# A change to a kernel

A Trainium2 kernel in raw Bass. Each change is traced through the code before it is run; then its result is given, and at the end why.

## The inputs

From the reference program:

~~~python
D_MODEL = 1024
BATCH = 1
SEQ = 1024
DEPTH = 2
D_MIX = D_MODEL
DN_HEADS = 4
DN_DK = 128
DN_DV = 128
DN_CONV = 4
DN_CHUNK = 64
DN_WIDTH = DN_HEADS * DN_DV
DN_KEY_WIDTH = DN_HEADS * DN_DK
GLA_HEADS = 4
GLA_DK = 64
GLA_DV = 128
GLA_GATE_RANK = 16
GLA_TAU = 16.0
GLA_CHUNK = 16
GLA_WIDTH = GLA_HEADS * GLA_DV
GLA_KEY_WIDTH = GLA_HEADS * GLA_DK
IN_SIZES = (DN_KEY_WIDTH, DN_KEY_WIDTH, DN_WIDTH,
            DN_WIDTH,
            DN_HEADS, DN_HEADS,
            GLA_KEY_WIDTH, GLA_KEY_WIDTH, GLA_WIDTH,
            GLA_WIDTH,
            GLA_GATE_RANK)
D_IN_PROJ = 3 * 512 + 512 + 4 + 4 + 256 + 256 + 512 + 512 + 16
DEEPNORM_ALPHA = (2.0 * DEPTH) ** 0.25
DEEPNORM_BETA = (8.0 * DEPTH) ** -0.25
NORM_EPS = 1e-6
GRID_W = 64
N_HEADS = 16
HEAD_DIM = D_MODEL // N_HEADS
NA_ROWS = 8
NA_COLS = 16
NA_QCOLS = NA_COLS
NA_KCOLS = 2 * NA_COLS
GQA_KV_HEADS = 4
GQA_GROUP = N_HEADS // GQA_KV_HEADS
Q_BLOCK = 128
ROPE_THETA = 10000.0
N_GROUPS = 4
TOP_K = 2
def setup_inputs(seed=0):
    out = dict(first_inputs(seed))
    for name, value in second_inputs(seed + 1).items():
        if name != "x":
            out[name + "_2"] = value
    return out
def setup_inputs(seed=0):
    import zlib
    import numpy as np
    out = dict(_drawn_inputs(seed))
    spreads = {}
    factors = {'gla_gate_b': 3.873,
     'dn_norm_g': 7.421,
     'gla_norm_g': 6.919,
     'ada_b_2': 4.082,
     'na_rpb_2': 8.0,
     'gqa_q_norm_2': 33.707,
     'gqa_k_norm_2': 28.215,
     'moe_b_group_2': 8.0,
     'moe_b_expert_2': 6.409}
    for name, (base, spread) in spreads.items():
        noise = np.random.default_rng([zlib.crc32(name.encode()), seed]).standard_normal(out[name].shape)
        drawn = base * np.exp(spread * noise) if base else spread * noise
        out[name] = __import__('jax').numpy.asarray(drawn.astype(out[name].dtype))
    for name, factor in factors.items():
        out[name] = (out[name] * factor).astype(out[name].dtype)
    return out
~~~

## The kernel

This version passes the check below. Parts that the changes do not touch are left out, as marked.

~~~python
import itertools
import numpy as np
import concourse.bass as bass
from concourse import mybir
F32 = mybir.dt.float32
I32 = mybir.dt.int32
ALU = mybir.AluOpType
ACT = mybir.ActivationFunctionType
AX = mybir.AxisListType
P = 128
SEQ = 1024
D = 1024
NT = SEQ // P
NK = D // P
# ... lines 15 to 18 left out
DN_HEADS, GLA_HEADS, DN_DK, GLA_DK, GLA_DV, RANK = 4, 4, 128, 64, 128, 16
# ... lines 20 to 27 left out
LEVELS = [1, 2, 4, 8, 16, 32, 64]
# ... lines 29 to 65 left out
class Steps:
    def __init__(self, engine, semaphore):
        self.engine, self.semaphore, self.count = engine, semaphore, 0
    def settle(self, instruction):
        self.count += 1
        instruction.then_inc(self.semaphore, 1)
        self.engine.wait_ge(self.semaphore, self.count)
def make_memory(nc):
    def sb(name, shape, dt=F32):
        return nc.alloc_sbuf_tensor("sb_" + name, shape, dt)
    m = Places()
    m.sem = {name: nc.alloc_semaphore(name) for name in SEMAPHORES}
# ... lines 78 to 80 left out
    m.pool_dma = [{name: nc.alloc_semaphore(f"{name}_{l}") for name in
# ... lines 82 to 84 left out
    m.ps = nc.alloc_psum_tensor("ps", [P, 8, HALF], F32)
# ... lines 86 to 89 left out
    m.work = sb("work", [P, 20 * SEQ])
    return m
def ident(m, n=P):
    return m.const[0:n, K_IDENT:K_IDENT + n]
def ones(m, rows=P):
    return m.const[0:rows, K_ONES:K_ONES + P]
def banks(m, b, rows=P):
    return m.ps[0:rows, b:b + 2, :].rearrange("p b n -> p (b n)")
def chunks(ap):
    return ap.rearrange("p (c n) -> p c n", n=P)
def spread(ap, n):
    return ap.unsqueeze(2).to_broadcast([ap.shape[0], ap.shape[1], n])
def each_chunk(ap, c=NT):
    return ap.unsqueeze(1).to_broadcast([ap.shape[0], c, ap.shape[1]])
# ... lines 104 to 118 left out
def load_columns(engine, dst, w, column, n, semaphore):
    engine.dma_start(dst, w[:, bass.ds(column, n)].rearrange("(k p) n -> p k n", p=P)).then_inc(semaphore, 16)
def more_memory(nc, m):
    def sb(name, shape, dt=F32):
        return nc.alloc_sbuf_tensor("sb_" + name, shape, dt)
    m.rows = sb("rows", [P, SEQ])
    m.a_log, m.dt_bias = sb("a_log", [36, 1]), sb("dt_bias", [36, 1])
    m.gate_w2 = sb("gate_w2", [64 + RANK, GLA_HEADS * GLA_DK])
    m.g_dram = nc.dram_tensor("scratch_g", [DEPTH, 8, SEQ], F32, kind="Internal").ap()
    m.x_dram = nc.dram_tensor("scratch_x", [SEQ, D], F32, kind="Internal").ap()
    m.one, m.eps6, m.eps5 = sb("one", [P, 1]), sb("eps6", [P, 1]), sb("eps5", [P, 1])
    m.conv, m.G_col, m.beta_col = sb("conv", [P, 52]), sb("G_col", [P, 4, NT]), sb("beta_col", [P, 4, NT])
    m.dn_g, m.gla_g, m.gate_b = m.conv[:, 48:49], m.conv[:, 49:50], m.conv[:, 50:52]
    m.cols, m.cols2 = sb("cols", [P, 64]), sb("cols2", [P, 64])
    m.stats, m.moments = sb("stats", [P, 2, 2, 6]), sb("moments", [P, NT, 2])
# ... lines 134 to 142 stand in the diff
    m.acc_dram = nc.dram_tensor("scratch_acc", [DEPTH, 6, P, D], F32, kind="Internal").ap()
    m.state, m.c_cols = sb("state", [P, 2, P]), sb("c_cols", [P, NK])
    m.v_tok = sb("v_tok", [P, 2, NT * HD])
def constants_stage(nc, m):
# ... lines 147 to 153 left out
DELTA, GATED = "delta", "gated"
# ... lines 155 to 162 left out
MOD_PAIRS = (0, 1, 2, 3, 4, 6)
# ... lines 164 to 167 left out
def piece_places():
    place, used = {}, {6: 0, 7: 0}
    for job, kind in enumerate(JOBS):
        for name, bank in DELTA_PIECES if kind == DELTA else GATED_PIECES:
# ... lines 172 to 175 left out
    for _ in range(n):
# ... lines 177 to 181 left out
def halves(ap):
    return [ap[:, half * HALF:(half + 1) * HALF] for half in range(2)]
SUB = P // 2
def diagonal(ap, block):
    rows = slice(block * SUB, (block + 1) * SUB)
# ... lines 187 to 192 left out
def hybrid_buffers(m):
    b = Places()
    unit = [m.work[:, n * SEQ:(n + 1) * SEQ] for n in range(20)]
# ... lines 196 to 199 left out
    b.X, b.XT, b.BT, b.T1 = unit[15], unit[16], unit[17:19], unit[19]
# ... lines 201 to 223 left out
ACT_SLOTS = {None: MOD_SLOTS, DELTA: {2: "k0", 3: "k1", 4: "decay", 5: "q1", 6: "squares", "u": "v1", "a0": "root", "a3": "z0", "end": "z1"},
             GATED: {2: "gate", 3: "k1", 4: "q0", 5: "q1", 6: "zA1", "u": "zB0", "a0": "zB1", "a2": "vA0", "a4": "vA1",
                     "a6": "vB0", "end": "vB1"}}
FIRST_GATED_SLOTS = {1: "k0", **ACT_SLOTS[GATED]}
DVE_SLOTS = {DELTA: {3: "k", 5: "q", "u": "v", "b1": "norm_k", "a2": "norm_q", "a3": "kk0", "a4": "kk1", "b4": "v_tok0",
                     "a5": "v_tok1", "a6": "k_tok0", "b6": "k_tok1", "a7": "qk0", "end": "qk1"},
             GATED: {0: "gate1", 1: "gate", 3: "B"}, None: {}}
POOL_SLOTS = {DELTA: {2: "difference", 3: "least", 5: "beta", 6: "upper"}, GATED: {}, None: {}}
def hybrid_stage(nc, m, l, a):
    s, b, place = m.sem, hybrid_buffers(m), piece_places()
# ... lines 234 to 240 left out
    convolved, silued, squared, rooted, normed = (s[f"signal_{n}"] for n in range(20, 25))
    least, decayed = s["signal_25"], s["signal_26"]
    xt_first, first_turned, x_first = s["signal_28"], s["signal_29"], s["signal_30"]
    b_ready, t_ready, t_copied, p_ready, x_ready, inverted, x_turned, xt_ready = (s[f"signal_{n}"] for n in range(31, 39))
# ... lines 245 to 263 left out
        bank, n = place[job, name]
# ... lines 265 to 267 left out
        bank, n = place[job, name]
# ... lines 269 to 273 left out
    with nc.Block() as block:
        @block.sync
        def _(sp):
# ... lines 277 to 321 left out
            for job, kind in enumerate(JOBS[1:], 1):
                before = job - 1
                pairs = iter(range(len(MOD_PAIRS) * (job - 2), len(MOD_PAIRS) * (job - 1)) if job >= 2 else ())
# ... lines 325 to 360 left out
        def _(pe):
# ... lines 362 to 509 left out
            def norm_sums(job):
                first = norms_before[job]
# ... lines 512 to 698 left out
        def _(act):
# ... lines 700 to 790 left out
            def norm_roots(job):
                first = norms_before[job]
# ... lines 793 to 800 left out
            def delta_body(j, work):
                slot = FIRST_GATED_SLOTS if kind_after(j) == GATED else ACT_SLOTS[kind_after(j)]
# ... lines 803 to 836 left out
            def gated_body(j, work):
                slot = ACT_SLOTS[kind_after(j)]
# ... lines 839 to 884 left out
            first = prologue(0)
# ... lines 886 to 894 left out
        def _(pool):
# ... lines 896 to 928 left out
            for j, kind in enumerate(JOBS):
                if kind == DELTA:
                    work, slot = prologue(j + 1), POOL_SLOTS[kind_after(j)]
# ... lines 932 to 947 left out
        def _(dve):
# ... lines 949 to 1024 left out
            def mix(job):
                first, g = norms_before[job], job - DN_HEADS
# ... lines 1027 to 1046 left out
            def delta_body(j, work):
                slot = DVE_SLOTS[kind_after(j)]
# ... lines 1049 to 1083 left out
            def gated_body(j, work):
                slot = DVE_SLOTS[kind_after(j)]
                g = j - DN_HEADS
                B, q, k = b.g_B[g], b.g_q[g], b.g_k[g]
                def exponent(n):
                    size = 2 * LEVELS[n]
                    blocks = B.rearrange("p (b n) -> p b n", n=size)
                    middle = blocks[:, :, LEVELS[n] - 1:LEVELS[n]].to_broadcast([P, SEQ // size, size])
# ... lines 1092 to 1097 left out
                def take(i, half):
                    n = 2 * i + half
                    column = K_LEVEL + (i - 1) * P if i else K_IDENT
                    mask = m.const[:, column:column + P].bitcast(I32).unsqueeze(1).to_broadcast([P, 4, P])
                    dve.wait_ge(a_ready, 16 * g + n + 1)
                    for head in range(2):
                        if n >= 2:
                            dve.wait_ge(a_taken, 32 * g + 2 * (n - 2) + head + 1)
                        dve.copy_predicated(chunks(halves(b.attn[head])[half]), mask,
                                            chunks(m.ps[:, 2 * (n % 3) + head, :])).then_inc(a_taken, 1)
# ... lines 1108 to 1165 left out
            first = prologue(0)
# ... lines 1167 to 1180 left out
    for dst, src in rows:
# ... lines 1182 to 1186 left out
def out_stage(nc, m, ln_g, ln_b, eps, gate=None, modulate=None, x_store=None, background=None, begun=0):
    s = m.sem
    unit = [m.work[:, n * SEQ:(n + 1) * SEQ] for n in range(20)]
    g_row, b_row, gate_row, scale_row, shift_row = unit[0:5]
# ... lines 1191 to 1193 left out
    order = (0, 4, 1, 5, 2, 6, 3, 7) if begun else range(NT)
# ... lines 1195 to 1197 left out
    with nc.Block() as block:
# ... lines 1199 to 1208 left out
        def _(pe):
# ... lines 1210 to 1219 left out
            for n, t in enumerate(order):
                if n >= 3:
                    pe.wait_ge(y_taken, n - 2)
                first = 0 if t == 0 else begun if t in part_of else 0
# ... lines 1224 to 1258 left out
        def _(dve):
            dve.memset(unit[14], 0.0).then_inc(s["dve_done"], 1)
            if gate is not None:
                dve.wait_ge(gate_loaded, 16)
                dve.tensor_scalar(gate_row, gate_row, 1.0, None, ALU.add).then_inc(gate_ready, 1)
                dve.wait_ge(gate_ready, 1)
            for n, t in enumerate(order):
# ... lines 1266 to 1270 left out
                if gate is not None:
                    dve.tensor_tensor(y[n % 2], y_t, gate_row, ALU.mult).then_inc(y_gated, 1)
# ... lines 1273 to 1288 left out
                dve.scalar_tensor_tensor(x, x, m.moments[:, t, 0:1], g_row, ALU.subtract, ALU.mult).then_inc(centred, 1)
# ... lines 1290 to 1304 left out
GRID = 64
NA_RHO = 14
def relative_bias(sp, m, a):
    s = m.sem
    rows = m.work[0:120, 14 * SEQ:14 * SEQ + 2 * P].rearrange("p (j n) -> p j n", j=2)
# ... lines 1310 to 1313 left out
    with sp.Fori(0, GRID) as i:
        dst = m.bias_dram[bass.ds((GRID - 1) - i, 1), :, :]
        sp.dma_start(dst.rearrange("a (j p) k -> p (a j) k", p=120),
                     rows[:, :, bass.ds(i, GRID)]).then_inc(s["stored"], 16)
    sp.wait_ge(s["stored"], 16 * GRID)
# ... lines 1319 to 1328 stand in the diff
    return min(max(2 * t - 4, 0), 8), 9 if 2 <= t <= 5 else 8
def neighbourhood_stage(nc, m, a):
    s = m.sem
    loaded = s["loaded_a"], s["loaded_b"], s["loaded_c"]
# ... lines 1333 to 1335 left out
    pairs, count = D // P, NA_STEPS
    w = [m.work[:, j * SEQ:(j + 1) * SEQ].rearrange("p (k n) -> p k n", k=NK) for j in range(3)]
    q, kT, v = ([m.work[:, (3 + 2 * j + n) * SEQ:(4 + 2 * j + n) * SEQ] for n in range(2)] for j in range(3))
    at = [9 * SEQ]
    def take(n):
        at[0] += n
        return m.work[:, at[0] - n:at[0]]
# ... lines 1343 to 1355 left out
    with nc.Block() as block:
        @block.sync
        def _(sp):
# ... lines 1359 to 1377 left out
            sp.wait_ge(projected, PIECES * pairs)
            load_out_weights(sp, m, a["na_w_o_2"][0], s["stored"])
            sp.wait_ge(s["stored"], 16 * (NK // 2))
        @block.tensor
        def _(pe):
            def project(pair):
                for j in range(PIECES):
# ... lines 1385 to 1387 left out
                    if j % 2 == 0:
                        pe.wait_ge(loaded[j // 2], 16 * (pair + 1))
# ... lines 1390 to 1407 left out
            def scores(i):
                pair, t = divmod(i, NT)
                first, rows = neighbourhood_window(t)
# ... lines 1411 to 1414 left out
                def part(head, b, start, n):
# ... lines 1416 to 1445 left out
            def weigh(i):
                pair, t = divmod(i, NT)
                first, rows = neighbourhood_window(t)
# ... lines 1449 to 1512 left out
        def _(dve):
# ... lines 1514 to 1524 left out
            def add_bias(i):
                pair, t = divmod(i, NT)
                first, rows = neighbourhood_window(t)
# ... lines 1528 to 1572 left out
KV_HEADS, GROUP = 4, 4
# ... lines 1574 to 1587 left out
def group_buffers(m):
    at, b = [0], Places()
    def take(n):
        at[0] += n
        return m.work[:, at[0] - n:at[0]]
# ... lines 1593 to 1600 left out
    b.part = [b.scratch[:, n * 320:(n + 1) * 320].rearrange("p (t h d) -> p t h d", t=half_tiles, h=n_norm)
              for n in range(4)]
# ... lines 1603 to 1606 left out
    for (dst, col, n), semaphore in zip(((slice(0, 4 * HD), g * 4 * HD, 4 * HD),
                                         (slice(4 * HD, 5 * HD), g * HD + D, HD),
                                         (slice(5 * HD, 6 * HD), g * HD + (D + KV_HEADS * HD), HD)), semaphores):
        load_columns(sp, w[:, :, dst], weights, col, n, semaphore)
def grouped_query_stage(nc, m, a):
    s = m.sem
    loaded, tables = s["loaded_a"], s["loaded_b"]
# ... lines 1614 to 1618 left out
    w, raw, scratch, square, part, q, k2, prob, probT = (b.w, b.raw, b.scratch, b.square, b.part, b.q, b.k2, b.prob, b.probT)
# ... lines 1620 to 1628 left out
    with nc.Block() as block:
# ... lines 1630 to 1719 left out
        def _(act):
            def evict(g, n):
# ... lines 1722 to 1733 left out
                else:
                    half, j = divmod(n - NT, 3)
                    dst = q[g % 2][j] if j < 2 else k2[g % 2]
# ... lines 1737 to 1763 left out
            for i in range(count):
                g, n = divmod(i, 16)
                more = g + 1 < KV_HEADS
# ... lines 1767 to 1812 left out
        def _(dve):
# ... lines 1814 to 1849 left out
            for i in range(count):
# ... lines 1851 to 1860 left out
                if g + 1 < KV_HEADS and n in GQA_ROOTS:
                    sum_squares(g + 1, GQA_ROOTS.index(n))
                if i:
                    finish(i - 1)
            finish(count - 1)
    end_stage(nc, m)
def pieces_done(units):
# ... lines 1868 to 1880 stand in the diff
    g_row, b_row, gate_row, scale_row, shift_row = unit[0:5]
    y, h, x_g_row, x_b_row = unit[5:7], unit[7:9], unit[9], unit[10]
    NL = N_GROUPS + N_EXPERTS
    early, late = [11 * SEQ], [0]
    def take(at, *shape):
        n = int(np.prod(shape))
        view = m.work[:, at[0]:at[0] + n]
        at[0] += n
        assert at[0] <= (12 if at is early else 5) * SEQ
        return view.rearrange("p (a b) -> p a b", b=shape[1]) if len(shape) == 2 else view
    w, bias, tokens_i, tokens, e_iota = (take(early, NK, NL), take(early, NL), take(early, NT).bitcast(I32), take(early, NT),
                                         take(early, N_EXPERTS))
    cum = take(early, NT + 1, N_EXPERTS)
    logits, diff, key_g, onehot_g = take(late, NT, NL), *(take(late, NT, N_GROUPS) for _ in range(3))
    top_g, g_id, first, prob, den = (take(late, NT, 1) for _ in range(5))
    prod, chosen, key = take(late, NT * N_EXPERTS), take(late, NT, PER_GROUP), take(late, NT, PER_GROUP)
    top_e, e_loc, e2 = take(late, NT, 2), take(late, NT, 2), take(late, NT, 1)
# ... lines 1898 to 1906 stand in the diff
    (y_ready, y_gated, y_taken, stats_ready, var_ready, ln_ready, root_ready, centred, x_done, scaled, h_done, turned,
     copied, h_stored, gate_ready, x_scaled, x_ready, logits_ready, hot_ready, ranked, exp_in, exp_out, placed, slots_summed,
     slots_ready, tokens_made) = (s[f"signal_{n}"] for n in range(26))
    rows_loaded, gate_loaded, shift_loaded, x_rows_loaded = s["loaded_a"], s["loaded_b"], s["loaded_c"], s["loaded_d"]
    w_loaded, bias_loaded, expert_loaded = s["loaded_e"], s["prefetched"], s["stored"]
    gathered = m.pool_dma[l]["gathered_a"]
    with nc.Block() as block:
        @block.sync
        def _(sp):
# ... lines 1916 to 1929 left out
            for t in range(NT):
# ... lines 1931 to 1934 left out
                sp.dma_start(m.h_dram[t * P:(t + 1) * P, :], h[t % 2]).then_inc(h_stored, 16)
# ... lines 1936 to 1985 left out
        def _(act):
            def copy_out(t):
                for half in range(2):
                    act.wait_ge(turned, 2 * t + half + 1)
                    act.copy(m.mixT[:, 4 * half:4 * half + 4, t * P:(t + 1) * P],
                             chunks(m.ps[:, 6 + half, :])).then_inc(copied, 1)
# ... lines 1992 to 2001 left out
            for n, part in enumerate((diff, e2)):
                act.wait_ge(exp_in, n + 1)
                act.activation(part, part, ACT.Exp).then_inc(exp_out, 1)
        @block.gpsimd
        def _(pool):
            pool.iota(tokens_i, pattern=[[P, NT]], base=0, channel_multiplier=1).then_inc(tokens_made, 1)
# ... lines 2008 to 2020 stand in the diff
            dve.wait_ge(gate_loaded, 16)
            dve.tensor_scalar(gate_row, gate_row, 1.0, None, ALU.add).then_inc(gate_ready, 1)
            dve.wait_ge(gate_ready, 1)
            if x_affine is not None:
                dve.wait_ge(x_rows_loaded, 32)
            for t in range(NT):
# ... lines 2027 to 2033 left out
                dve.tensor_tensor(y[t % 2], banks(m, 2 * (t % 2)), gate_row, ALU.mult).then_inc(y_gated, 1)
# ... lines 2035 to 2046 left out
                dve.scalar_tensor_tensor(x, x, m.moments[:, t, 0:1], g_row, ALU.subtract, ALU.mult).then_inc(centred, 1)
# ... lines 2048 to 2070 left out
            dve.tensor_tensor(diff, group_logits, top_g.to_broadcast([P, NT, N_GROUPS]), ALU.subtract).then_inc(exp_in, 1)
# ... lines 2072 to 2084 left out
            dve.tensor_tensor(e2, top_e[:, :, 1:2], top_e[:, :, 0:1], ALU.subtract).then_inc(exp_in, 1)
# ... lines 2086 to 2094 left out
            dve.tensor_reduce(prob, diff, AX.X, ALU.add)
            do(dve.tensor_scalar(den, e2, 1.0, None, ALU.add))
            do(dve.tensor_tensor(den, den, prob, ALU.mult))
            do(dve.reciprocal(first, den))
# ... lines 2099 to 2126 stand in the diff
            for half in range(2):
                dve.tensor_tensor(places[:, half * NT:(half + 1) * NT, :], each_chunk(iota),
                                  spread(place[:, half * NT:(half + 1) * NT], P), ALU.is_equal).then_inc(placed, 1)
            do(dve.scalar_tensor_tensor(dest, place, float(N_BLOCKS), slot, ALU.mult, ALU.add))
# ... lines 2131 to 2136 stand in the diff
            do(dve.tensor_scalar(ids, ids, float(N_EXPERTS - 1), None, ALU.min))
            dve.tensor_copy(m.overflow[:, 0:OVERFLOW], ids)
            dve.tensor_copy(m.overflow[:, OVERFLOW:OVERFLOW + 1], ends[:, N_EXPERTS - 1:N_EXPERTS])
    end_stage(nc, m)
    m.xT, m.mixT = m.mixT, m.xT
def expert_buffers(m, turned_place, other_place):
# ... lines 2143 to 2157 stand in the diff
    for dst, name, semaphore in zip((buffers.gate_up[n][:, 0, :, :], buffers.gate_up[n][:, 1, :, :], buffers.down[n]),
                                    ("gate", "up", "down"), (semaphores[0], semaphores[0], semaphores[1])):
# ... lines 2160 to 2178 stand in the diff
            pe.wait_ge(*gathered(n))
            if n:
                pe.wait_ge(x_copied, 2 * n)
# ... lines 2182 to 2188 stand in the diff
                pe.wait_ge(x_copied, 2 * (n + 1))
                if n >= 2:
                    pe.wait_ge(multiplied, n - 1)
                if loaded(n, 0):
                    pe.wait_ge(*loaded(n, 0))
            for k in range(NK):
                for j in range(QUARTERS):
# ... lines 2196 to 2208 stand in the diff
            pe.wait_ge(h_copied, n + 1)
            if n:
# ... lines 2211 to 2217 stand in the diff
                                         b.down[n % 2][:, k, j * 2 * P:(j + 1) * 2 * P],
# ... lines 2219 to 2225 stand in the diff
        for n in range(n_blocks):
            if n + 1 < n_blocks:
                product(n + 1, 0)
            turn_h(n)
            if n + 1 < n_blocks:
                product(n + 1, 1)
# ... lines 2232 to 2250 stand in the diff
            copy_x(1)
        for n in range(n_blocks):
# ... lines 2253 to 2259 stand in the diff
                silu(n + 1)
    @block.vector
# ... lines 2262 to 2277 stand in the diff
            copy_x(1)
            dve.wait_ge(s["loaded_c"], 16 * QUARTERS)
            dve.tensor_scalar(b.gate_row, b.gate_row, 1.0, None, ALU.add).then_inc(s["dve_done"], 1)
            dve.wait_ge(s["dve_done"], 1)
        for n in range(n_blocks):
            if n + 2 < n_blocks:
                copy_x(n + 2)
# ... lines 2285 to 2295 stand in the diff
    stored = s["stored"], s["prefetched"]
    with nc.Block() as block:
# ... lines 2298 to 2307 stand in the diff
                    sp.dma_start(b.gate_up[n % 2][:, part, :, :], source(n, name)).then_inc(loads[n % 2][0], 16)
            def load_down(n):
                sp.dma_start(b.down[n % 2], source(n, "down")).then_inc(loads[n % 2][1], 16)
            load_down(1)
            for j in range(QUARTERS):
                sp.dma_start(b.gate_row[j * STRIP:(j + 1) * STRIP, :],
                             gate[j * 2 * P:(j + 1) * 2 * P].partition_broadcast(STRIP)).then_inc(s["loaded_c"], 16)
            load_rows(sp, list(zip(b.ln_rows, ln_rows)), s["loaded_e"])
            sp.wait_ge(up_ready, 1)
            load_gate_up(2)
            for n in range(N_FIXED):
                if n + 3 < N_FIXED:
                    sp.wait_ge(up_ready, n + 2)
                    load_gate_up(n + 3)
                sp.wait_ge(y_ready, n + 1)
# ... lines 2323 to 2329 stand in the diff
                sp.wait_ge(s["loaded_e"], 16 * len(ln_rows))
        @block.gpsimd
        def _(pool):
# ... lines 2333 to 2345 stand in the diff
    with nc.Fori(0, OVERFLOW - later) as o:
        with nc.If(overflow_blocks > o + later):
            with nc.Block() as block:
                @block.sync
                def _(sp):
                    expert = sp.value_load(m.overflow[0:1, bass.ds(o + later, 1)], min_val=0, max_val=N_EXPERTS - 1)
                    load_expert(sp, m, a, l, b, 0, expert, loads[0])
                    sp.wait_ge(y_copied, 1)
                    store_rows(sp, b.y[0], y_blocks[:, bass.ds(o + N_FIXED, 1), :], s["stored"])
                    sp.wait_ge(s["stored"], 16 * QUARTERS)
                @block.gpsimd
                def _(pool):
# ... lines 2358 to 2367 stand in the diff
    s = m.sem
    unit = [m.work[:, n * SEQ:(n + 1) * SEQ] for n in range(20)]
    y = [[unit[2 * n + c] for c in range(2)] for n in range(4)]
    g_row, b_row = expert_buffers(m, m.xT, m.mixT).ln_rows
# ... lines 2372 to 2375 left out
    x_sum, square_sum, scrap = m.cols[:, 16:24], m.cols[:, 24:32], unit[11]
    columns_loaded = s["loaded_a"]
    gathered = [m.pool_dma[l][name] for name in ("combined_a", "combined_b", "combined_c", "combined_d")]
    first_loaded = s["loaded_b"], s["loaded_c"], s["loaded_d"]
    with nc.Block() as block:
        @block.sync
        def _(sp):
            if columns is not None:
                for dst, src in zip((ln_g, ln_b, shift, scale), columns):
                    sp.dma_start(dst, src.rearrange("(k p) -> p k", p=P), allow_slow_non_contiguous=True).then_inc(
# ... lines 2386 to 2388 left out
                for loaded in first_loaded:
                    sp.wait_ge(loaded, 16)
# ... lines 2391 to 2396 left out
        def _(pool):
            for t in range(NT):
                if t >= 4:
                    pool.wait_ge(x_mixed, t - 3)
                for c in range(TOP_K):
                    pool.indirect_dma_start(y[t % 4][c], None, m.y_dram, bass.IndirectOffsetOnAxis(
                        m.dest[:, c, t:t + 1], 0)).then_inc(gathered[t % 4], 16)
        @block.tensor
        def _(pe):
# ... lines 2406 to 2417 left out
            def begin_projection(n):
                for loaded in first_loaded:
                    pe.wait_ge(loaded, 16)
# ... lines 2421 to 2435 left out
        def _(act):
            def weigh(t):
                act.wait_ge(gathered[t % 4], 32 * (t // 4 + 1))
                act.activation(y[t % 4][0], y[t % 4][0], ACT.Copy, scale=m.gates[:, t, 0:1]).then_inc(weighted, 1)
            def copy_out(pair):
                act.wait_ge(turned, 2 * pair + 2)
                act.wait_ge(columns_ready, 1)
                for k in range(NK // 2):
                    dst, src = turned_out(k, pair)
# ... lines 2445 to 2478 left out
        def _(dve):
# ... lines 2480 to 2507 left out
            def copy_out(pair):
                dve.wait_ge(turned, 2 * pair + 2)
                for k in range(NK // 2, NK):
                    dst, src = turned_out(k, pair)
# ... lines 2512 to 2583 left out
~~~

## The check

Each version is built for the chip and then run in the instruction-level simulator with its race detector on. The run must end, and the outputs must be finite and agree with the reference within bounds. A version can fail by a data race, a semaphore race, a deadlock, NaN or inf, wrong values, a read of memory that it has not written, or a refusal by the build. The simulator fills memory that was never written with NaN and refuses most reads of bytes that still belong to an earlier tile.

## Change 1, to the kernel above

~~~diff
--- before.py
+++ after.py
@@ -134,9 +134,10 @@
     m.mods = nc.dram_tensor("scratch_mods", [DEPTH, 6 * D], F32, kind="Internal").ap()
     m.gates, m.dest = sb("gates", [P, NT, TOP_K]), sb("dest", [P, TOP_K, NT], I32)
     m.overflow, m.slots = sb("overflow", [P, OVERFLOW + 1], I32), sb("slots", [P, N_BLOCKS], I32)
+    m.expert_of = sb("expert_of", [P, 1], I32)
     m.index = sb("index", [P, 2], I32)
     m.h_dram = nc.dram_tensor("scratch_h", [SEQ, D], F32, kind="Internal").ap()
-    m.y_dram = nc.dram_tensor("scratch_y", [CAP * N_BLOCKS, D], F32, kind="Internal").ap()
+    m.y_dram = nc.dram_tensor("scratch_y", [P * N_BLOCKS, D], F32, kind="Internal").ap()
     m.bias_dram = nc.dram_tensor("scratch_bias", [64, 240, 64], F32, kind="Internal").ap()
     m.spare = sb("spare", [P, 3 * HALF + 2 * HD + 512])
     m.turned, m.rope_gain = m.spare[:, 0:3 * HALF], m.spare[:, 3 * HALF:]
@@ -1319,10 +1320,11 @@
 def clear_overflow(sp, m):
     s = m.sem
     sp.wait_ge(s["dve_done"], 1)
-    y_blocks = m.y_dram.rearrange("(p b) d -> p b d", p=CAP)
-    for b in range(N_EXPERTS, N_BLOCKS):
-        sp.dma_start(y_blocks[:, b, :], m.work[0:CAP, 14 * SEQ:15 * SEQ]).then_inc(s["stored"], 16)
-    sp.wait_ge(s["stored"], 16 * OVERFLOW)
+    y_blocks = m.y_dram.rearrange("(p b) d -> p b d", p=P)
+    places = [(b, rows_of(b)) for b in range(WIDE_BLOCKS, N_EXPERTS)] + [(b, 0) for b in range(N_FIXED, N_BLOCKS)]
+    for b, first in places:
+        sp.dma_start(y_blocks[first:P, b, :], m.work[first:P, 14 * SEQ:15 * SEQ]).then_inc(s["stored"], 16)
+    sp.wait_ge(s["stored"], 16 * len(places))
 NA_STEPS = NT * (D // P)
 PIECES = 6
 def neighbourhood_window(t):
@@ -1868,13 +1870,30 @@
     return units // 4 if units <= 4 * NT else min(NT + units - 4 * NT, GQA_PIECES)
 N_GROUPS, PER_GROUP, N_EXPERTS, D_EXPERT, TOP_K = 4, 8, 32, 512, 2
 STRIP = 32
-STRIPS = 3
-CAP = STRIPS * STRIP
 QUARTERS = P // STRIP
-OVERFLOW = SEQ * TOP_K // CAP
+N_FIRST = 2
+WIDE_BLOCKS, MIDDLE_BLOCKS = 8, 20
+OVERFLOW = 20
 N_BLOCKS = N_EXPERTS + OVERFLOW
+N_FIXED = N_EXPERTS + 1
 ID_SHIFT = 64
-ROUND = 1.5 * 2.0 ** 23
+ROUND_TO_P = 1.5 * 2.0 ** 23 * P
+ROUND_TO_SHIFT = 1.5 * 2.0 ** 23 * ID_SHIFT
+def strips_of(block):
+    return 4 - (block >= WIDE_BLOCKS) - (block >= MIDDLE_BLOCKS) if block < N_EXPERTS else 4
+def rows_of(block):
+    return strips_of(block) * STRIP
+def blocks_in_turn():
+    wide = [N_EXPERTS, *range(N_FIRST, WIDE_BLOCKS)]
+    middle, narrow = list(range(WIDE_BLOCKS, MIDDLE_BLOCKS)), list(range(MIDDLE_BLOCKS, N_EXPERTS))
+    order, strips = list(range(N_FIRST)), 4 * N_FIRST
+    while wide or middle or narrow:
+        ahead = strips - 3 * len(order)
+        of = narrow if ahead > 0 and len(narrow) > 1 else wide or middle or narrow if ahead < 0 else middle or wide or narrow
+        order.append(of.pop(0))
+        strips += strips_of(order[-1])
+    return order
+TURNS = blocks_in_turn()
 def out_route_stage(nc, m, l, a, ln_g, ln_b, gate, modulate, x_affine=None):
     s = m.sem
     unit = [m.work[:, n * SEQ:(n + 1) * SEQ] for n in range(20)]
@@ -1898,9 +1917,11 @@
     pairs = TOP_K * NT
     e_id, rank, over_q, start, over, slot, place, dest = (take(late, pairs) for _ in range(8))
     hot, chosen_hot, both = take(late, pairs, N_EXPERTS), take(late, pairs, N_EXPERTS), take(late, NT, N_EXPERTS)
-    more, ends, starts = (take(late, N_EXPERTS) for _ in range(3))
+    more, ends, starts, counts, at_block, spare_e = (take(late, N_EXPERTS) for _ in range(6))
+    at_choice, spare_c = (take(late, pairs) for _ in range(2))
+    larger, before = take(late, N_EXPERTS, N_EXPERTS), take(early, N_EXPERTS)
     blocks = take(late, pairs, N_BLOCKS)
-    compare, ids = take(late, OVERFLOW, N_EXPERTS), take(late, OVERFLOW)
+    compare, ids = larger[:, 0:OVERFLOW, :], take(late, OVERFLOW)
     places = m.work[:, 5 * SEQ:5 * SEQ + pairs * P].rearrange("p (a b) -> p a b", b=P)
     iota = m.const[:, K_IOTA:K_IOTA + P]
     experts = expert_buffers(m, m.mixT, m.xT)
@@ -2008,13 +2029,16 @@
             pool.wait_ge(slots_ready, 1)
             pool.wait_ge(h_stored, 16 * NT)
             pool.indirect_dma_start(experts.x[0], None, m.h_dram,
-                                    bass.IndirectOffsetOnAxis(m.slots[0:CAP, 0:1], 0)).then_inc(gathered, 16)
+                                    bass.IndirectOffsetOnAxis(m.slots[:, 0:1], 0)).then_inc(gathered, 16)
             pool.wait_ge(gathered, 16)
         @block.vector
         def _(dve):
             st = Steps(dve, s["dve_step"])
             do = st.settle
             dve.memset(cum[:, 0, :], 0.0)
+            do(dve.tensor_scalar(before, iota[:, 0:N_EXPERTS], -1.0, float(ID_SHIFT - 1), ALU.mult, ALU.add))
+            dve.memset(before[:, 0:1], 2.0 ** 22)
+            dve.memset(before[:, 1:N_FIRST], 2.0 ** 21)
             dve.tensor_scalar(e_iota, iota[:, 0:N_EXPERTS], float(ID_SHIFT * (PER_GROUP + 1)), None, ALU.subtract)
             dve.wait_ge(tokens_made, 1)
             dve.tensor_copy(tokens, tokens_i)
@@ -2099,28 +2123,43 @@
             dve.tensor_copy(m.gates[:, :, 0:1], first)
             do(dve.tensor_tensor(m.gates[:, :, 1:2], first, e2, ALU.mult))
             def full_blocks(dst, x):
-                do(dve.tensor_scalar(dst, x, CAP / 2 - 0.5, 1.0 / CAP, ALU.subtract, ALU.mult))
-                do(dve.tensor_scalar(dst, dst, ROUND, None, ALU.add))
-                do(dve.tensor_scalar(dst, dst, ROUND, None, ALU.subtract))
+                do(dve.tensor_scalar(dst, x, P / 2 - 0.5, ROUND_TO_P, ALU.subtract, ALU.add))
+                do(dve.tensor_scalar(dst, dst, ROUND_TO_P, 1.0 / P, ALU.subtract, ALU.mult))
+            def skip_places(dst, at, n, spare, least):
+                do(dve.tensor_scalar(spare, at, MIDDLE_BLOCKS - 0.5, None, ALU.is_gt))
+                do(dve.scalar_tensor_tensor(spare, at, WIDE_BLOCKS - 0.5, spare, ALU.is_gt, ALU.add))
+                do(dve.scalar_tensor_tensor(dst, spare, float(STRIP), n, ALU.mult, ALU.add))
+                do(dve.scalar_tensor_tensor(spare, dst, least - 0.5, spare, ALU.is_gt, ALU.mult))
+                do(dve.scalar_tensor_tensor(dst, spare, float(STRIP), n, ALU.mult, ALU.add))
             dve.wait_ge(ranked, 1)
             ranks = m.ps[:, 5, 0:NT * N_EXPERTS].rearrange("p (t n) -> p t n", t=NT)
-            do(dve.tensor_scalar(ends, m.ps[:, 5, NT * N_EXPERTS:(NT + 1) * N_EXPERTS], 1.0, None, ALU.subtract))
+            do(dve.tensor_copy(counts, m.ps[:, 5, NT * N_EXPERTS:(NT + 1) * N_EXPERTS]))
+            do(dve.scalar_tensor_tensor(ends, counts, float(ID_SHIFT), before, ALU.mult, ALU.add))
+            do(dve.tensor_tensor(larger, each_chunk(ends, N_EXPERTS), spread(ends, N_EXPERTS), ALU.is_gt))
+            do(dve.tensor_reduce(at_block.unsqueeze(2), larger, AX.X, ALU.add))
+            skip_places(ends, at_block, counts, spare_e, P + 1)
+            do(dve.tensor_scalar(ends, ends, 1.0, None, ALU.subtract))
             full_blocks(more, ends)
             do(dve.tensor_scalar(more, more, 0.0, None, ALU.max))
             do(dve.tensor_tensor_scan(ends, ones(m)[:, 0:N_EXPERTS], more, 0.0, ALU.mult, ALU.add))
             do(dve.tensor_tensor(starts, ends, more, ALU.subtract))
-            do(dve.scalar_tensor_tensor(starts, starts, float(N_EXPERTS - 1), iota[:, 0:N_EXPERTS], ALU.add, ALU.subtract))
+            do(dve.scalar_tensor_tensor(starts, starts, float(ID_SHIFT), at_block, ALU.mult, ALU.add))
             do(dve.tensor_tensor(chosen_hot.rearrange("p (t c) e -> p t c e", c=TOP_K), hot_4,
                                  ranks.unsqueeze(2).to_broadcast([P, NT, TOP_K, N_EXPERTS]), ALU.mult))
             do(dve.tensor_reduce(rank.unsqueeze(2), chosen_hot, AX.X, ALU.add))
             do(dve.tensor_tensor(chosen_hot, hot, each_chunk(starts, pairs), ALU.mult))
             do(dve.tensor_reduce(start.unsqueeze(2), chosen_hot, AX.X, ALU.add))
-            full_blocks(over_q, rank)
-            do(dve.scalar_tensor_tensor(place, over_q, -float(CAP), rank, ALU.mult, ALU.add))
+            do(dve.tensor_scalar(over, start, ID_SHIFT / 2 - 0.5, ROUND_TO_SHIFT, ALU.subtract, ALU.add))
+            do(dve.tensor_scalar(over, over, ROUND_TO_SHIFT, None, ALU.subtract))
+            do(dve.tensor_tensor(at_choice, start, over, ALU.subtract))
+            do(dve.scalar_tensor_tensor(start, over, 1.0 / ID_SHIFT, at_choice, ALU.mult, ALU.subtract))
+            skip_places(place, at_choice, rank, spare_c, P)
+            full_blocks(over_q, place)
+            do(dve.scalar_tensor_tensor(place, over_q, -float(P), place, ALU.mult, ALU.add))
             do(dve.tensor_scalar(over, over_q, 0.0, None, ALU.is_gt))
             do(dve.tensor_tensor(slot, over_q, start, ALU.add))
-            do(dve.tensor_tensor(slot, slot, over, ALU.mult))
-            do(dve.scalar_tensor_tensor(slot, e_id, float(ID_SHIFT * (PER_GROUP + 1)), slot, ALU.add, ALU.add))
+            do(dve.scalar_tensor_tensor(slot, slot, float(N_EXPERTS - 1), over, ALU.add, ALU.mult))
+            do(dve.tensor_tensor(slot, slot, at_choice, ALU.add))
             do(dve.tensor_tensor(blocks, each_chunk(iota[:, 0:N_BLOCKS], pairs), spread(slot, N_BLOCKS), ALU.is_equal))
             by_tile = blocks.rearrange("p (t c) b -> p t (c b)", c=TOP_K)
             do(dve.tensor_tensor(by_tile, by_tile, spread(tokens, TOP_K * N_BLOCKS), ALU.mult))
@@ -2131,6 +2170,9 @@
             dve.tensor_copy(m.dest[:], dest.rearrange("p (t c) -> p c t", c=TOP_K))
             dve.wait_ge(slots_summed, 1)
             dve.tensor_copy(m.slots[:], m.ps[:, 0, 0:N_BLOCKS]).then_inc(slots_ready, 1)
+            do(dve.scalar_tensor_tensor(spare_e, at_block, tokens[:, 0:1], iota[:, 0:N_EXPERTS], ALU.is_equal, ALU.mult))
+            do(dve.tensor_reduce(more[:, 0:1], spare_e, AX.X, ALU.add))
+            dve.tensor_copy(m.expert_of[:], more[:, 0:1])
             do(dve.tensor_tensor(compare, ends.unsqueeze(1).to_broadcast([P, OVERFLOW, N_EXPERTS]),
                                  spread(iota[:, 0:OVERFLOW], N_EXPERTS), ALU.is_le))
             do(dve.tensor_reduce(ids.unsqueeze(2), compare, AX.X, ALU.add))
@@ -2143,15 +2185,14 @@
     here, other, work = (t.rearrange("p a n -> p (a n)") for t in (turned_place[:], other_place[:], m.work[:].unsqueeze(1)))
     both = lambda v: v.rearrange("p (c k n) -> p c k n", c=2, n=D_EXPERT)
     k4 = lambda v: v.rearrange("p (k n) -> p k n", n=D)
-    strips = lambda v: v[:, 0:STRIPS * P].rearrange("p (g n) -> p g n", n=P)
     unit = [work[:, n * SEQ:(n + 1) * SEQ] for n in range(20)]
     b = Places()
     b.gate_up = [both(work[:, 12 * SEQ:20 * SEQ]), both(other)]
     b.down = [k4(here[:, 0:4 * SEQ]), k4(work[:, 0:4 * SEQ])]
-    b.x = [here[0:CAP, n * SEQ:(n + 1) * SEQ] for n in (4, 5)]
+    b.x = [here[:, n * SEQ:(n + 1) * SEQ] for n in (4, 5)]
     b.x_turned = [chunks(here[:, n * SEQ:(n + 1) * SEQ]) for n in (6, 7)]
-    b.act, b.act_turned = [strips(v) for v in halves(unit[4])], [strips(v) for v in halves(unit[5])]
-    b.y = [v[:, 0:STRIPS * 2 * P].rearrange("p (g n) -> p g n", n=2 * P) for v in unit[6:8]]
+    b.act, b.act_turned = [chunks(v) for v in halves(unit[4])], [chunks(v) for v in halves(unit[5])]
+    b.y = [v.rearrange("p (g n) -> p g n", n=2 * P) for v in unit[6:8]]
     b.gate_row, b.ln_rows = unit[8][:, 0:2 * P], unit[9:11]
     return b
 def load_expert(sp, m, a, l, buffers, n, expert, semaphores):
@@ -2160,19 +2201,20 @@
         sp.dma_start(dst, a[f"moe_w_{name}_2"][l, bass.ds(expert, 1)].rearrange("a (k p) n -> p (a k) n", p=P)).then_inc(
             semaphore, 16)
 def store_rows(sp, y, rows, semaphore):
+    strips = rows.shape[0] // STRIP
     for j in range(QUARTERS):
         at = slice(j * 2 * P, (j + 1) * 2 * P)
         sp.dma_start(rows[:, :, at].rearrange("(g i) a n -> i (a g) n", i=STRIP),
-                     y[j * STRIP:(j + 1) * STRIP, :, :]).then_inc(semaphore, 16)
-def expert_engines(nc, m, block, b, n_blocks, loaded, gathered):
+                     y[j * STRIP:(j + 1) * STRIP, 0:strips, :]).then_inc(semaphore, 16)
+def expert_engines(nc, m, block, b, strips, loaded, gathered):
     s = m.sem
     x_turned, x_copied, up_ready, silued, multiplied, y_ready, y_copied = (s[f"signal_{n}"] for n in range(7))
     h_turned, h_copied = s["signal_11"], s["signal_12"]
     stored = s["stored"], s["prefetched"]
     tile = [slice(j * STRIP, (j + 1) * STRIP) for j in range(QUARTERS)]
+    n_blocks = len(strips)
     def strip_sums(bank, rows=slice(0, P)):
-        return m.ps[rows, bank:bank + 2, :].rearrange("p b n -> p (b n)")[:, 0:STRIPS * 2 * P].rearrange(
-            "p (g n) -> p g n", n=2 * P)
+        return m.ps[rows, bank:bank + 2, :].rearrange("p b (g n) -> p (b g) n", n=2 * P)
     @block.tensor
     def _(pe):
         def turn_x(n):
@@ -2182,7 +2224,8 @@
             if n >= 2:
                 pe.wait_ge(h_copied, n - 1)
             for k in range(NK):
-                last = pe.transpose(banks(m, 0)[:, k * P:k * P + CAP], b.x[n % 2][:, k * P:(k + 1) * P], ident(m, CAP))
+                rows = strips[n] * STRIP
+                last = pe.transpose(banks(m, 0)[:, k * P:k * P + rows], b.x[n % 2][0:rows, k * P:(k + 1) * P], ident(m, rows))
             last.then_inc(x_turned, 1)
         def product(n, g):
             if g == 0:
@@ -2196,13 +2239,13 @@
                     last = pe.matmul(strip_sums(2 + 2 * (n % 2), tile[j])[:, g, :],
                                      b.x_turned[n % 2][:, k, g * STRIP:(g + 1) * STRIP],
                                      b.gate_up[n % 2][:, :, k, j * P:(j + 1) * P], start=(k == 0), stop=(k == NK - 1))
-            if g == STRIPS - 1:
+            if g == strips[n] - 1:
                 last.then_inc(up_ready, 1)
         def turn_h(n):
             pe.wait_ge(multiplied, n + 1)
             if n + 1 < n_blocks:
                 pe.wait_ge(x_copied, 2 * (n + 2))
-            for g in range(STRIPS):
+            for g in range(strips[n]):
                 last = pe.transpose(m.ps[:, 0, g * P:(g + 1) * P], b.act[n % 2][:, g, :], ident(m))
             last.then_inc(h_turned, 1)
         def down(n):
@@ -2211,7 +2254,7 @@
                 pe.wait_ge(y_copied, n)
             if loaded(n, 1):
                 pe.wait_ge(*loaded(n, 1))
-            for g in range(STRIPS):
+            for g in range(strips[n]):
                 for k in range(QUARTERS):
                     for j in range(QUARTERS):
                         last = pe.matmul(strip_sums(6, tile[j])[:, g, :], b.act_turned[n % 2][:, g, tile[k]],
@@ -2219,7 +2262,7 @@
                                          start=(k == 0), stop=(k == QUARTERS - 1))
             last.then_inc(y_ready, 1)
         turn_x(0)
-        for g in range(STRIPS):
+        for g in range(strips[0]):
             product(0, g)
         if n_blocks > 1:
             turn_x(1)
@@ -2232,19 +2275,20 @@
             if n + 2 < n_blocks:
                 turn_x(n + 2)
             if n + 1 < n_blocks:
-                for g in range(2, STRIPS):
+                for g in range(2, strips[n + 1]):
                     product(n + 1, g)
             down(n)
     @block.scalar
     def _(act):
         def copy_x(n):
             act.wait_ge(x_turned, n + 1)
-            act.copy(b.x_turned[n % 2][:, 0:4, 0:CAP], chunks(m.ps[:, 0, :])[:, :, 0:CAP]).then_inc(x_copied, 1)
+            rows = strips[n] * STRIP
+            act.copy(b.x_turned[n % 2][:, 0:4, 0:rows], chunks(m.ps[:, 0, :])[:, :, 0:rows]).then_inc(x_copied, 1)
         def silu(n):
             act.wait_ge(up_ready, n + 1)
             if n >= 2:
                 act.wait_ge(h_turned, n - 1)
-            act.activation(b.act[n % 2], strip_sums(2 + 2 * (n % 2))[:, :, 0:P], ACT.Silu).then_inc(silued, 1)
+            act.activation(b.act[n % 2][:, 0:strips[n], :], strip_sums(2 + 2 * (n % 2))[:, 0:strips[n], 0:P], ACT.Silu).then_inc(silued, 1)
         copy_x(0)
         silu(0)
         if n_blocks > 1:
@@ -2253,7 +2297,7 @@
             act.wait_ge(h_turned, n + 1)
             if n >= 2:
                 act.wait_ge(y_ready, n - 1)
-            act.copy(b.act_turned[n % 2], chunks(m.ps[:, 0, 0:STRIPS * P])).then_inc(h_copied, 1)
+            act.copy(b.act_turned[n % 2][:, 0:strips[n], :], chunks(m.ps[:, 0, :])[:, 0:strips[n], :]).then_inc(h_copied, 1)
             if n + 2 < n_blocks:
                 copy_x(n + 2)
             if n + 1 < n_blocks:
@@ -2262,16 +2306,18 @@
     def _(dve):
         def copy_x(n):
             dve.wait_ge(x_turned, n + 1)
-            dve.tensor_copy(b.x_turned[n % 2][:, 4:8, 0:CAP], chunks(m.ps[:, 1, :])[:, :, 0:CAP]).then_inc(x_copied, 1)
+            rows = strips[n] * STRIP
+            dve.tensor_copy(b.x_turned[n % 2][:, 4:8, 0:rows], chunks(m.ps[:, 1, :])[:, :, 0:rows]).then_inc(x_copied, 1)
         def take(n):
             dve.wait_ge(y_ready, n + 1)
             if n >= 2:
                 dve.wait_ge(stored[n % 2], 16 * QUARTERS * (n // 2))
-            dve.tensor_tensor(b.y[n % 2], strip_sums(6), each_chunk(b.gate_row, STRIPS), ALU.mult).then_inc(y_copied, 1)
+            dve.tensor_tensor(b.y[n % 2][:, 0:strips[n], :], strip_sums(6)[:, 0:strips[n], :],
+                              each_chunk(b.gate_row, strips[n]), ALU.mult).then_inc(y_copied, 1)
         def multiply(n):
             dve.wait_ge(silued, n + 1)
-            dve.tensor_tensor(b.act[n % 2], b.act[n % 2], strip_sums(2 + 2 * (n % 2))[:, :, P:2 * P],
-                              ALU.mult).then_inc(multiplied, 1)
+            act = b.act[n % 2][:, 0:strips[n], :]
+            dve.tensor_tensor(act, act, strip_sums(2 + 2 * (n % 2))[:, 0:strips[n], P:2 * P], ALU.mult).then_inc(multiplied, 1)
         copy_x(0)
         multiply(0)
         if n_blocks > 1:
@@ -2285,11 +2331,10 @@
             if n + 1 < n_blocks:
                 multiply(n + 1)
             take(n)
-N_FIXED = N_EXPERTS + 4
 def experts_stage(nc, m, a, l, gate, ln_rows=()):
     s = m.sem
     b = expert_buffers(m, m.xT, m.mixT)
-    y_blocks = m.y_dram.rearrange("(p b) d -> p b d", p=CAP)
+    y_blocks = m.y_dram.rearrange("(p b) d -> p b d", p=P)
     x_turned, up_ready, y_ready, y_copied, tokens_ready = (s[f"signal_{n}"] for n in (0, 2, 5, 6, 7))
     gathered = (m.pool_dma[l]["gathered_a"], m.pool_dma[l]["gathered_b"])
     loads = [[s["loaded_a"], s["loaded_b"]], [s[f"signal_{n}"] for n in (8, 9)]]
@@ -2298,10 +2343,11 @@
         @block.sync
         def _(sp):
             def source(n, name):
-                w = a[f"moe_w_{name}_2"]
-                if n < N_EXPERTS:
-                    return w[l, n].rearrange("(k p) n -> p k n", p=P)
-                expert = sp.value_load(m.overflow[0:1, n - N_EXPERTS:n - N_EXPERTS + 1], min_val=0, max_val=N_EXPERTS - 1)
+                w, at = a[f"moe_w_{name}_2"], TURNS[n]
+                if at < N_FIRST:
+                    return w[l, at].rearrange("(k p) n -> p k n", p=P)
+                place = m.expert_of[at:at + 1, 0:1] if at < N_EXPERTS else m.overflow[0:1, 0:1]
+                expert = sp.value_load(place, min_val=0, max_val=N_EXPERTS - 1)
                 return w[l, bass.ds(expert, 1)].rearrange("a (k p) n -> p (a k) n", p=P)
             def load_gate_up(n):
                 for part, name in enumerate(("gate", "up")):
@@ -2323,7 +2369,8 @@
                 if n + 2 < N_FIXED:
                     load_down(n + 2)
                 sp.wait_ge(y_copied, n + 1)
-                store_rows(sp, b.y[n % 2], y_blocks[:, n:n + 1, :], stored[n % 2])
+                at = TURNS[n]
+                store_rows(sp, b.y[n % 2], y_blocks[0:rows_of(at), at:at + 1, :], stored[n % 2])
             for n in range(2):
                 sp.wait_ge(stored[n], 16 * QUARTERS * ((N_FIXED + 1 - n) // 2))
             if ln_rows:
@@ -2333,13 +2380,14 @@
             for n in range(1, N_FIXED):
                 if n >= 2:
                     pool.wait_ge(x_turned, n - 1)
-                pool.indirect_dma_start(b.x[n % 2], None, m.h_dram,
-                                        bass.IndirectOffsetOnAxis(m.slots[0:CAP, n:n + 1], 0)).then_inc(gathered[n % 2], 16)
+                at, rows = TURNS[n], rows_of(TURNS[n])
+                pool.indirect_dma_start(b.x[n % 2][0:rows, :], None, m.h_dram, bass.IndirectOffsetOnAxis(
+                    m.slots[0:rows, at:at + 1], 0)).then_inc(gathered[n % 2], 16)
         def loaded(n, part):
             if part == 0:
                 return (loads[n % 2][0], 32 * (n // 2)) if n >= 2 else None
             return (loads[n % 2][1], 16 * ((n + 1) // 2)) if n else None
-        expert_engines(nc, m, block, b, N_FIXED, loaded, lambda n: (gathered[n % 2], 16 * (n // 2 + 1)))
+        expert_engines(nc, m, block, b, [strips_of(at) for at in TURNS], loaded, lambda n: (gathered[n % 2], 16 * (n // 2 + 1)))
     end_stage(nc, m)
     overflow_blocks = nc.values_load(m.overflow[0:1, OVERFLOW:OVERFLOW + 1], min_val=0, max_val=OVERFLOW)
     later = N_FIXED - N_EXPERTS
@@ -2358,10 +2406,10 @@
                     pool.tensor_copy(m.index[:, 0:1], m.slots[:, bass.ds(o + N_FIXED, 1)]).then_inc(s["pool_step"], 1)
                     pool.wait_ge(s["pool_step"], 1)
                     pool.indirect_dma_start(b.x[0], None, m.h_dram, bass.IndirectOffsetOnAxis(
-                        m.index[0:CAP, 0:1], 0)).then_inc(m.pool_dma[l]["gathered_more"], 16)
+                        m.index[:, 0:1], 0)).then_inc(m.pool_dma[l]["gathered_more"], 16)
                     pool.wait_ge(m.pool_dma[l]["gathered_more"], (o + 1) * 16)
                     pool.sem_inc(tokens_ready, 1)
-                expert_engines(nc, m, block, b, 1, lambda n, part: (loads[0][part], (32, 16)[part]),
+                expert_engines(nc, m, block, b, [4], lambda n, part: (loads[0][part], (32, 16)[part]),
                                lambda n: (tokens_ready, 1))
             end_stage(nc, m)
 def combine_stage(nc, m, l, columns=None, out=None, first_weights=None):
~~~

### Trace

1. Hunks in order.
 - Memory: new `m.expert_of` [P,1] int32; `m.y_dram` becomes 128 rows per block.
 - `clear_overflow`: clears the unused tails of the smaller blocks plus blocks N_FIXED..51, on `stored`.
 - Constants: OVERFLOW 20, N_BLOCKS 52, N_FIXED 33; blocks of 4, 3 or 2 strips; `TURNS`.
 - `out_route_stage`: new scratch in `late` and `early`, `compare` over `larger`, a 128-row first gather, ranking of experts by count, new place and slot arithmetic, `expert_of`.
 - `expert_buffers`, `store_rows`, `expert_engines`: strips per block; PSUM banks 0-7; `signal_0..6`, `signal_11/12`.
 - `experts_stage`: sources, stores and gathers by `TURNS`; overflow loop offset 1 and 4 strips.

2. `TURNS`. Start [0,1], strips 8, ahead 2. Blocks 20 and 21 follow, giving 12 strips for 4 entries, ahead 0. The twelve middles 8..19 keep ahead at 0. Then 32 and the wide blocks 2..7 each raise it to 1 and a narrow block lowers it: seven pairs. Three narrows stay and are taken by `middle or wide or narrow` and then `wide or middle or narrow`. Total 2+2+12+14+3 = 33 = N_FIXED, with no pop from an empty list.

3. Scratch space. `late`: 288+96+40+256+64+64+16+16+8 = 848; eight pairs of 16 make 976; `hot`, `chosen_hot`, `both` make 2256; six of 32 make 2448; two of 16 make 2480; `larger` 1024 makes 3504; `blocks` 16*52 makes 4336; `ids` 4356, under 5120. `early`: 288+36+8+8+32+288+32 = 692, under 1024.
 The old `late` total was 2256+96+848+672+21 = 3893, so `blocks` and `ids` now reach unit[4], `shift_row`. Can a reader of `shift_row` still be active? `blocks` is written after `dve.wait_ge(ranked, 1)`, and the ranks derive from logits of every shifted tile. The shift's own lines are left out, but that data dependence precedes the write.

4. Ranking key. `before` is 63-e (settled), then column 0 is 2^22 and column 1 is 2^21. The key `counts*64 + before` is at most about 2^22+65536+63, exact in fp32 and distinct per expert. `each_chunk(ends, 32)` puts j on the inner axis and `spread` puts i on the middle one, so the X reduce gives the number of larger keys. Experts 0 and 1 take blocks 0 and 1, matching the weights with `at < N_FIRST`. The two memsets are unsettled, but the DVE queue is strict FIFO and many settled instructions, plus the `ranked` wait, lie between them and the read.

5. Rounding. ROUND_TO_P is 1.5*2^30, where fp32 spacing is 128. x=0 gives -63.5 and rounds to 0; 127 gives 63.5 and 0; 128 gives 64.5 and 128; -1 gives -128, then more = -1, clipped to 0. No half-integer is a tie. ROUND_TO_SHIFT is 1.5*2^29, spacing 64: at_block 0..31 gives -31.5..-0.5, all rounded to the lower multiple. Both are floors.

6. `skip_places`. For a middle expert, spare = 1: count 96 gives 128, not above 128.5, so no skip; 97 gives 129, skip, and (129-1)/128 = 1 overflow block. For ranks, 95+32=127 is not above 127.5; 96+32=128 skips, so over_q=1 and place 0. A narrow expert at count 65 and rank 64 works likewise with 64. Counts and ranks agree.

7. Slot. `start` is 64*s+a; `over`=64*s; `at_choice`=a; `start` becomes s-a. An overflowing choice gives (over_q+s-a+31)+a = 32+s+over_q-1; the other gives a. Is 20 overflow blocks enough for 2048 choices? Costly mixes: eight at 129 plus ten at 97 cost 2002 and give 18; fifteen at 129 give 15; two at 1024 give 14; narrow overflow needs twenty experts at 65 first and yields at most 11. No tried mix passes 20. Slots end at 51, inside N_BLOCKS, and `dest` = place*52+slot matches `"(p b) d"` with p=128.

8. `expert_of`: `at_block == tokens[:,0:1]`, and tokens column 0 holds the partition number from the iota. The product with `iota` and the reduce give the expert for block p. `compare` overwrites `larger` only after its last read. `at_block` and `tokens` sit elsewhere. The value is copied to int32 before `end_stage`, as `m.overflow` is; the SP reads come in a later block. Block 32 uses `m.overflow[0:1, 0:1]`, overflow expert 0, which agrees with step 7. SP now makes three `value_load`s for each of 31 turns; whether registers suffice, the printed lines do not show.

9. `clear_overflow`: 24 tails (blocks 8..31) and 19 whole blocks make 43 transfers, and the wait is 16*43. `dve.memset(unit[14], 0.0)` covers 128 partitions before `dve_done`. Fixed stores write rows 0..rows_of-1, so every row has a writer.

10. PSUM. `"p b (g n) -> p (b g) n"` with n=256 gives strips 0,1 in the first bank and 2,3 in the second; no strip crosses a bank. Do groups sharing a bank and quadrant overlap? Each g runs through all k before the next, so `start` clears bits of finished groups only, and the Trainium skill's PSUM page says data stays. `turn_h` at four strips fills exactly bank 0. It waits `x_copied` 2*(n+2), while `turn_x(n+2)` waits for `h_copied` n+1. Bank 0 stays exclusive.

11. Pipeline trips. n=0: strips[0]=4, `up_ready` at g=3. n=2 has 2 strips (block 20): `product(2,1)` raises `up_ready` to 3, and `range(2, 2)` adds nothing after it. Does an early `up_ready` let SP overwrite weights? It rides on the last matmul of that product, and matmuls complete in order. Silu, multiply and take read only 0:strips, all written. Last, n=32: no n+1 work. Final `stored` waits: 17 even and 16 odd blocks, 64 each, matching (34//2, 33//2).

12. Operands. `turn_x` uses 64, 96 or 128 rows with `ident` of the same size; gathers fill those rows and transposes read only those. The x slot is reused after `x_turned` n-1. `store_rows` takes strips from the row count (64 rows gives g=2). `b.x[0]` in the route stage now covers 128 partitions after `slots_ready`, which follows all logit reads of `mixT`; its row 96..127 consumers wait on `gathered`.

13. Overflow loop: o from 0 to 18 addresses blocks 33..51, columns 1..19 of `m.overflow`, and `m.index` all 128 rows. `[4]` gives one block with `up_ready` at g=3.

14. No fault was followed to a failure. The riskiest new access is the SP read of `m.expert_of[at:at+1, 0:1]`, closed by `dve.tensor_copy(m.expert_of[:], more[:, 0:1])` before `end_stage(nc, m)`. The register count for those loads is the chief unseen risk. The forecast is a pass.

Verdict before the run: it passes the check (chance of passing: 79 in 100).

### Result

The version passed the check. It also gave the right result on a Trainium2 chip.

## Why change 1 passed

A near version failed with a data race:

~~~text
RaceCondition: Single-core race (core 0)
WRITE(sb_work) without proper synchronization with prior op WRITE(sb_work) which is DVE instruction #1706, but this WRITE is only synchronized with DVE instructions through #1704.
Prior Instruction I-15639 : DVE TensorScalarPtr out=[dt.float32@sb_work_set+11924:[[20480, 128], [1, 32]]] in=[dt.float32@sb_const_set+2432:[[2633, 128], [1, 32]], -1, 63] op0=AluOpType.mult reverse0=False op1=AluOpType.add reverse1=False apply_transpose=False is_tensor_scalar_addr=False is_scalar_tensor_tensor=False is_tensor_tensor_scan=False negate_second_output=False 
[cut]
~~~

From that version to this one:

~~~diff
--- before.py
+++ after.py
@@ -1322,7 +1322,8 @@
     sp.wait_ge(s["dve_done"], 1)
     y_blocks = m.y_dram.rearrange("(p b) d -> p b d", p=P)
-    for b in range(N_EXPERTS, N_BLOCKS):
-        sp.dma_start(y_blocks[:, b, :], m.work[:, 14 * SEQ:15 * SEQ]).then_inc(s["stored"], 16)
-    sp.wait_ge(s["stored"], 16 * OVERFLOW)
+    places = [(b, rows_of(b)) for b in range(WIDE_BLOCKS, N_EXPERTS)] + [(b, 0) for b in range(N_FIXED, N_BLOCKS)]
+    for b, first in places:
+        sp.dma_start(y_blocks[first:P, b, :], m.work[first:P, 14 * SEQ:15 * SEQ]).then_inc(s["stored"], 16)
+    sp.wait_ge(s["stored"], 16 * len(places))
 NA_STEPS = NT * (D // P)
 PIECES = 6
@@ -2036,5 +2037,5 @@
             do = st.settle
             dve.memset(cum[:, 0, :], 0.0)
-            dve.tensor_scalar(before, iota[:, 0:N_EXPERTS], -1.0, float(ID_SHIFT - 1), ALU.mult, ALU.add)
+            do(dve.tensor_scalar(before, iota[:, 0:N_EXPERTS], -1.0, float(ID_SHIFT - 1), ALU.mult, ALU.add))
             dve.memset(before[:, 0:1], 2.0 ** 22)
             dve.memset(before[:, 1:N_FIRST], 2.0 ** 21)
~~~

The tight place is the write-write order on `before`. One `tensor_scalar` fills all 32 columns; then `dve.memset(before[:, 0:1], 2.0 ** 22)` and `dve.memset(before[:, 1:N_FIRST], 2.0 ** 21)` overwrite columns 0 and 1.

Here the fill is `do(dve.tensor_scalar(before, ...))`. `settle` attaches `then_inc` and then runs `wait_ge`, so the fill has completed before a memset starts.

The near version lacked that `do`. Its message names the prior write: a TensorScalarPtr at sb_work offset 11924 with 32 columns, multiplied by -1 plus 63. That is `before`: 11*1024 + 288+36+8+8+32+288 = 11924. The prior write is DVE instruction #1706, while the later write is synchronised only through #1704. The later write is cut from the message; it is likely the first memset.

The deciding rule comes from the message: an overlapping write on VectorE needs synchronisation with the earlier write, here a completed increment and a wait, and queue order does not count. The two memsets touch different columns, and settled instructions follow them before the key reads `before`.

The near diff also changes `clear_overflow`, from 20 whole-block transfers to 43 transfers; those lines only read `m.work`, so the message does not concern that part. Whether the missing wait would have harmed a chip is not run.

The trace in hindsight. Step 4 came closest: it marks the fill "(settled)" and orders the memsets against the read, but it does not test the memsets' overwrite of the fill, which is where the near version failed. Step 14 named `m.expert_of` as riskiest instead.

Step 7 is false in "needs twenty experts at 65 first and yields at most 11". Experts 0 and 1 hold wide blocks by key even with no tokens, so eighteen suffice and twelve narrow overflows fit: 30*65 = 1950. Its best listed mix gives 18, but six at 129, twelve at 97 and one at 65 use 2003 and give 19, still within 20.

The pass settles the register doubt in steps 8 and 14. Step 3 rested partly on left-out shift lines.

To carry over. When a change fills a buffer and then overwrites part of it on VectorE, check for a completed increment and wait, or an explicit drain, between the two writes, as well as before the first read.
